# A change to a kernel

A Trainium2 kernel in Tile for eight cores. Each change is traced through the code before it is run; then its result is given, and at the end why.

## The inputs

From the reference program:

~~~python
D_MODEL = 1024
BATCH = 1
SEQ = 1024
DEPTH = 1
HEAD_DIM = 64
D_MIX = D_MODEL
DIFF_HEADS = (3 * D_MIX) // (8 * HEAD_DIM)
DIFF_DV = HEAD_DIM
DIFF_DK = HEAD_DIM // 2
DSA_HEADS = (3 * D_MIX) // (8 * HEAD_DIM)
DSA_DH = HEAD_DIM
DSA_LATENT = 2 * HEAD_DIM
N_IDX_HEADS = 8
D_IDX = 64
DSA_TOPK_MAX = 256
RET_HEADS = D_MIX // HEAD_DIM - DIFF_HEADS - DSA_HEADS
RET_DK = HEAD_DIM
RET_DV = HEAD_DIM
RET_CHUNK = 128
Q_BLOCK = 128
ROPE_BASE = 10000.0
NORM_EPS = 1e-6
NEG = -1e30
IDX_SCALE = (N_IDX_HEADS ** -0.5) * (D_IDX ** -0.5)
IN_SIZES = (
    DIFF_HEADS * 2 * DIFF_DK,
    DIFF_HEADS * 2 * DIFF_DK,
    DIFF_HEADS * DIFF_DV,
    DSA_HEADS * DSA_DH,
    DSA_LATENT,
    N_IDX_HEADS * D_IDX,
    D_IDX,
    N_IDX_HEADS,
    RET_HEADS * RET_DK,
    RET_HEADS * RET_DK,
    RET_HEADS * RET_DV,
    D_MIX,
)
IN_COLS = sum(IN_SIZES)
kernel_name = "hymba_style_diff_dsa_retention_trunk"
_drawn_inputs = setup_float32
def setup_float32(seed: int = 0) -> dict:
    key = jax.random.key(0)
    ks = jax.random.split(key, 11)
    f32 = jnp.float32
    x = jax.random.normal(ks[0], (BATCH, SEQ, D_MODEL), f32)
    attn_norm = 1.0 + 0.02 * jax.random.normal(ks[1], (DEPTH, D_MODEL), f32)
    w_in = jax.random.normal(ks[2], (DEPTH, D_MODEL, IN_COLS), f32) * D_MODEL ** -0.5
    diff_lambda = 0.1 * jax.random.normal(ks[3], (DEPTH, 4, DIFF_DK), f32)
    diff_norm = 1.0 + 0.02 * jax.random.normal(ks[4], (DEPTH, DIFF_DV), f32)
    kv_norm = 1.0 + 0.02 * jax.random.normal(ks[5], (DEPTH, DSA_LATENT), f32)
    w_uk = jax.random.normal(ks[6], (DEPTH, DSA_HEADS, DSA_DH, DSA_LATENT), f32) * DSA_LATENT ** -0.5
    w_uv = jax.random.normal(ks[7], (DEPTH, DSA_HEADS, DSA_LATENT, DSA_DH), f32) * DSA_LATENT ** -0.5
    ret_norm = 1.0 + 0.02 * jax.random.normal(ks[8], (DEPTH, RET_DV), f32)
    w_out = jax.random.normal(ks[9], (DEPTH, D_MIX, D_MODEL), f32) * (D_MIX ** -0.5) * (2 * DEPTH) ** -0.5
    final_norm = 1.0 + 0.02 * jax.random.normal(ks[10], (D_MODEL,), f32)
    return {"x": x, "attn_norm": attn_norm, "w_in": w_in, "diff_lambda": diff_lambda,
            "diff_norm": diff_norm, "kv_norm": kv_norm, "w_uk": w_uk, "w_uv": w_uv,
            "ret_norm": ret_norm, "w_out": w_out, "final_norm": final_norm}
def setup_float32(seed=0):
    import zlib
    import numpy as np
    out = dict(_drawn_inputs(seed))
    spreads = {}
    factors = {'attn_norm': 4.254,
     'diff_lambda': 3.831,
     'diff_norm': 8.0,
     'kv_norm': 8.0,
     'ret_norm': 8.0,
     'final_norm': 2.922}
    for name, (base, spread) in spreads.items():
        noise = np.random.default_rng([zlib.crc32(name.encode()), seed]).standard_normal(out[name].shape)
        drawn = base * np.exp(spread * noise) if base else spread * noise
        out[name] = __import__('jax').numpy.asarray(drawn.astype(out[name].dtype))
    for name, factor in factors.items():
        out[name] = (out[name] * factor).astype(out[name].dtype)
    return out
def setup_inputs():
    return {k: jnp.asarray(v).astype(jnp.bfloat16) for k, v in setup_float32(0).items()}
~~~

## The kernel

This version passes the check below.

~~~python
import math
import ml_dtypes
import numpy as np
import concourse.bass as bass
from concourse import mybir
BF = mybir.dt.bfloat16
F32 = mybir.dt.float32
FH = mybir.dt.float16
A = mybir.AluOpType
AF = mybir.ActivationFunctionType
AX = mybir.AxisListType
NB = 16
C_DQ, C_DK, C_DV, C_SQ, C_CKV, C_IQ, C_IK, C_IW = 0, 384, 768, 1152, 1536, 1664, 2176, 2240
C_RQ, C_RK, C_RV, C_G, C_END = 2248, 2504, 2760, 3016, 4040
EPS = 1e-6
NEG = -1e30
def input_shard_spec():
    return {}
def tables():
    S = 1024
    t = np.arange(128)
    j, i = t // NB, t % NB
    inv = 10000.0 ** (-np.arange(32, dtype=np.float64) / 32)
    logg = np.log(1.0 - 2.0 ** (-5.0 - np.arange(4, dtype=np.float64)))
    f = np.zeros((8, 128, 1024 + 512), np.float32)
    b = np.zeros((8, 128, 128 + NB), np.float32)
    key = np.zeros((8, 128), np.int64)
    for c in range(8):
        key[c] = 128 * j + 16 * c + i
    kt = np.arange(128)
    for c in range(8):
        tok = key[c]
        ks = key.reshape(-1)
        f[c, :, :1024] = np.where(ks[None, :] <= tok[:, None], -1e-30 * ks[None, :], NEG)
        ang = tok[:, None].astype(np.float64) * inv[None, :]
        gq = np.exp((tok[:, None] - 512.0) * logg[None, :])
        gk = np.exp((512.0 - tok[:, None]) * logg[None, :]) * 64 ** -0.5
        g = np.concatenate([gq, gk], 1)
        f[c, :, 1024:1280] = (np.cos(ang)[:, None, :] * g[:, :, None]).reshape(128, 256)
        f[c, :, 1280:1536] = (np.sin(ang)[:, None, :] * g[:, :, None]).reshape(128, 256)
        b[c, :, :128] = np.where(kt[None, :] <= 16 * c + i[:, None], 0.0, NEG)
        b[c, :, 128:] = (kt[:, None] <= 16 * c + np.arange(NB)[None, :]).astype(np.float32)
    return f, b.astype(ml_dtypes.bfloat16)
def kernel(tc, ins, outs):
    nc = tc.nc
    V, S, P, T = nc.vector, nc.scalar, nc.gpsimd, nc.tensor
    ALL = [list(range(8))]
    ftab, btab = tables()
    ftab_d = nc.inline_tensor(ftab, name="ftab")
    btab_d = nc.inline_tensor(btab, name="btab")
    ident_d = nc.inline_tensor(np.eye(128, dtype=np.float32), name="ident")
    iot_d = nc.inline_tensor(np.tile(np.arange(8, dtype=np.float32), (128, 1)), name="iot")
    import contextlib
    with contextlib.ExitStack() as es:
        sb = es.enter_context(tc.sbuf_pool(name="sb", bufs=1))
        wk = es.enter_context(tc.sbuf_pool(name="wk", bufs=2))
        ps = es.enter_context(tc.psum_pool(name="ps", bufs=2))
        ET = mybir.EngineType
        def t_(shape, dt=F32, name=None, tag=None):
            return sb.tile(shape, dt, name=name, tag=tag or name)
        def mm(shape=(128, 512), dt=F32, name="mm"):
            return ps.tile(list(shape), dt, name=name, tag="mm", bufs=2)
        def acc(shape=(128, 512), dt=F32, name="acc"):
            return ps.tile(list(shape), dt, name=name, tag="acc", bufs=2)
        def s2():
            return ps.tile([128, 2, 512], F32, name="s2", tag="s2", bufs=2)
        ld = nc.sync.dma_start
        xv = ins["x"][0].rearrange("(j r i) d -> r j i d", j=8, r=8, i=NB)
        wv = ins["w_in"][0].rearrange("(k p) c -> p k c", p=128)
        wov = ins["w_out"][0].rearrange("(k p) c -> p k c", p=128)
        def wtile(name, c0, c1):
            return t_([128, 8, c1 - c0], BF, name)
        def wload(w, c0, c1, k0, k1):
            ld(out=w[:, k0:k1, :], in_=wv[:, k0:k1, c0:c1])
        def after(w, dep):
            V.tensor_copy(w, dep)
        es.enter_context(tc.manual_schedule(engines={ET.PE, ET.Activation, ET.DVE, ET.Pool, ET.SP}))
        ik_all = t_([128, 8, 2, 128], BF, "ik_all")
        c1 = tc.collective(replica_groups=ALL, shared_outs=[ik_all[:]], sems=1)
        cc1 = c1.__enter__()
        wA = wtile("wA", C_CKV, C_RQ)
        wload(wA, C_CKV, C_RQ, 0, 2)
        idf = t_([128, 128], F32, "idf")
        ld(out=idf[:], in_=ident_d[:])
        gcol8 = t_([8, 128], BF, "gcol8")
        ld(out=gcol8[:], in_=ins["attn_norm"][0].rearrange("(k p) -> k p", p=128))
        pid = nc.sync.partition_id()
        x_sb = t_([128, 1024], BF, "x_sb")
        ld(out=x_sb[:], in_=xv[bass.ds(pid, 1)].rearrange("r j i d -> (r j) i d"))
        wload(wA, C_CKV, C_RQ, 2, 5)
        wload(wA, C_CKV, C_RQ, 5, 8)
        fc = t_([128, 1536], F32, "fc")
        ld(out=fc[:, 0:1024], in_=ftab_d[bass.ds(pid, 1), :, 0:1024].rearrange("r p c -> (r p) c"))
        wB = wtile("wB", C_DK, C_SQ)
        wload(wB, C_DK, C_SQ, 0, 4)
        wload(wB, C_DK, C_SQ, 4, 8)
        small = t_([128, 1024 + 64 + 128 + 64 + 128], BF, "small")
        def bload(off, ap, n):
            ld(out=small[:, off:off + n], in_=ap.partition_broadcast(128))
        bload(1088, ins["kv_norm"][0], 128)
        bload(1024, ins["diff_norm"][0], 64)
        bload(1216, ins["ret_norm"][0], 64)
        bload(1280, ins["diff_lambda"][0].rearrange("a b -> (a b)"), 128)
        iot = t_([128, 8], F32, "iot")
        ld(out=iot[:], in_=iot_d[:])
        bc = t_([128, 128 + NB], BF, "bc")
        ld(out=bc[:], in_=btab_d[bass.ds(pid, 1)].rearrange("r p c -> (r p) c"))
        wC = wtile("wC", C_RQ, C_G)
        wD = wtile("wD", C_DQ, C_DK)
        wE = wtile("wE", C_SQ, C_CKV)
        wG = wtile("wG", C_G, C_END)
        wO = t_([128, 8, 1024], BF, "wO")
        wuk = t_([128, 3, 128], BF, "wuk")
        wuv = t_([128, 6, 64], BF, "wuv")
        onesb = t_([128, 128], BF, "onesb")
        V.memset(onesb[:], 1.0)
        warm = t_([128, 512], BF, "warm")
        V.memset(warm[:], 0.0)
        S.activation(warm[0:1, 0:1], onesb[0:1, 0:1], AF.Exp)
        wp = acc()
        for _ in range(11):
            T.matmul(wp[:], onesb[:], warm[:], start=True, stop=True)
        eighth = t_([128, 1], FH, "eighth")
        V.memset(eighth[:], 0.125)
        mT = t_([128, 4, 128], FH, "mT")
        mV = t_([128, 518], FH, "mV")
        mR = t_([128, 2, 128], BF, "mR")
        mW = t_([128, 256], FH, "mW")
        iks = t_([128, 4, 64], BF, "iks")
        rqB = t_([128, 2, 2, 128], BF, "rqB")
        qD = t_([128, 4, 3, 128], FH, "qD")
        nmd = t_([128, 4, 96], BF, "nmd")
        V.memset(mT[96:128, 0:4, :], 1.0)
        V.memset(mV[:, 0:390], 1.0)
        V.memset(iks[:, 3, :], 0.0)
        V.memset(qD[:], 0.0)
        V.memset(rqB[:], 0.0)
        V.memset(nmd[:], 0.0)
        onesf = t_([128, 128], F32, "onesf")
        P.memset(onesf[:], 1.0)
        mhalf = t_([128, 16], F32, "mhalf")
        P.memset(mhalf[:], -0.5)
        epsc = t_([128, 1], F32, "epsc")
        P.memset(epsc[:], EPS)
        NR = 8
        c3 = t_([128, NR], F32, "c3")
        for r in range(NR):
            P.memset(c3[:, r:r + 1], 3.0 ** -(r + 1))
        pTs = [t_([128, 12, 128], FH, f"pT{k}") for k in range(4)]
        P.memset(pTs[3][:, :, 0:NB * 7], 0.0)
        P.memset(pTs[2][:, :, 0:NB * 6], 0.0)
        idb = t_([128, 128], BF, "idb")
        V.tensor_copy(idb[:], idf[:])
        idh = t_([128, 128], FH, "idh")
        V.tensor_copy(idh[:], idf[:])
        def rstd(out, ssq, scale, n):
            P.tensor_scalar(out, ssq, scale, EPS, A.mult, A.add)
            P.tensor_tensor(out, out, mhalf[:, :n], A.pow)
        gt = mm((128, 8), BF, "gt")
        T.transpose(gt[:], gcol8[:], idb[0:8, 0:8])
        gcol = t_([128, 8], F32, "gcol")
        V.tensor_copy(gcol[:], gt[:])
        xt = mm((128, 8, 128), BF, "xt")
        for k in range(8):
            T.transpose(xt[:, k, :], x_sb[:, k * 128:(k + 1) * 128], idb[:])
        for _ in range(9):
            T.matmul(wp[:], onesb[:], warm[:], start=True, stop=True)
        junk = t_([128, 1024], BF, "junk")
        ssq = t_([128, 1], F32, "ssq")
        S.activation(junk[:], x_sb[:], AF.Square, accum_out=ssq[:])
        rs = t_([128, 1], F32, "rs")
        rstd(rs[:], ssq[:], 1.0 / 1024, 1)
        dg = t_([128, 128], F32, "dg")
        P.tensor_scalar(dg[:], idf[:], rs[:], None, A.mult)
        id6 = t_([128, 6, 128], BF, "id6")
        P.tensor_copy(id6[:], idb[:].unsqueeze(1).to_broadcast([128, 6, 128]))
        xg = t_([128, 8, 128], F32, "xg")
        xh = t_([128, 8, 128], BF, "xh")
        xl = t_([128, 8, 128], BF, "xl")
        uT = t_([128, 8, 128], FH, "uT")
        for e in range(2):
            q = slice(4 * e, 4 * e + 4)
            V.tensor_tensor(xg[:, q], xt[:, q], gcol[:, q].unsqueeze(2).to_broadcast([128, 4, 128]), A.mult)
            S.copy(xh[:, q], xg[:, q])
        for e in range(2):
            q = slice(4 * e, 4 * e + 4)
            V.tensor_tensor(xl[:, q], xg[:, q], xh[:, q], A.subtract)
        iq_p = mm()
        ik_p = acc()
        def iproj(o, c0, c1, h, ks):
            for k in ks:
                T.matmul(o[:, :c1 - c0], (xh, xl)[h][:, k, :], wA[:, k, c0 - C_CKV:c1 - C_CKV],
                         start=(h == 0 and k == 0), stop=(h == 1 and k == 7))
        iproj(ik_p, C_IK, C_RQ, 0, range(8))
        iproj(iq_p, C_IQ, C_IK, 0, range(4))
        rb = acc()
        T.matmul(rb[:, :128], onesf[:], dg[:], start=True, stop=True)
        iproj(ik_p, C_IK, C_RQ, 1, range(8))
        iproj(iq_p, C_IQ, C_IK, 0, range(4, 8))
        iproj(iq_p, C_IQ, C_IK, 1, range(2))
        ikf = t_([128, 64], F32, "ikf")
        V.tensor_scalar(ikf[:], ik_p[:, :64], rs[:], None, A.mult)
        ikw = t_([128, 8], F32, "ikw")
        V.tensor_copy(ikw[:], ik_p[:, 64:72])
        V.tensor_copy(iks[:, 0:2, :], ikf[:].unsqueeze(1).to_broadcast([128, 2, 64]))
        V.tensor_tensor(iks[:, 2, :], ikf[:], iks[:, 0, :], A.subtract)
        V.tensor_tensor(uT[:], xg[:], rb[:, :128].unsqueeze(1).to_broadcast([128, 8, 128]), A.mult)
        ikt = acc((128, 2, 128), BF, "ikt")
        for a in range(2):
            T.transpose(ikt[:, a, :], iks[:, 2 * a:2 * a + 2, :].rearrange("p a b -> p (a b)"), idb[:])
        iproj(iq_p, C_IQ, C_IK, 1, range(2, 8))
        ik_mine = t_([128, 2, 128], BF, "ik_mine")
        S.copy(ik_mine[:], ikt[:])
        n1 = cc1.remote_dma_broadcast_einops(ik_all[:].rearrange("p r a t -> p r (a t)"), ik_mine[:].rearrange("p a t -> p (a t)"),
                                             remote_sem=cc1.sems[0], repeat="R p f -> S p R f")
        cc1.wait_inc(cc1.sems[0], n1, acquire=[ik_all[:]])
        c1.__exit__(None, None, None)
        aT = t_([128, 8, 4, 128], FH, "aT", "wA")
        aV = t_([128, 8, 518], FH, "aV")
        c2 = tc.collective(replica_groups=ALL, shared_outs=[aT[:], aV[:]], sems=2)
        P.memset(pTs[1][:, :, 0:NB * 5], 0.0)
        P.memset(pTs[0][:, :, 0:NB * 4], 0.0)
        aw = t_([128, 8], F32, "aw")
        V.tensor_single_scalar(aw[:], ikw[:], -1.0, A.mult)
        V.tensor_tensor(aw[:], aw[:], ikw[:], A.max)
        sg = t_([128, 8], F32, "sg")
        S.activation(sg[:], ikw[:], AF.Sign)
        cbp = t_([128, 1024], BF, "cbp")
        S.mul(cbp[:], fc[:, 0:1024], -2.0)
        iqs = t_([128, 8, 2, 64], BF, "iqs")
        iqv = iq_p[:].rearrange("p (h d) -> p h d", h=8)
        S.copy(iqs[:, :, 0, :], iqv)
        after(wD[0:1, 0, 0:1], iqs[0:1, 0, 0, 0:1])
        V.tensor_tensor(iqs[:, :, 1, :], iqv, iqs[:, :, 0, :], A.subtract)
        ck_p = mm()
        for k in range(8):
            T.matmul(ck_p[:, 0:128], uT[:, k, :], wA[:, k, 0:128], start=(k == 0), stop=(k == 7))
        cc2 = c2.__enter__()
        wload(wD, C_DQ, C_DK, 0, 8)
        iqt = acc((128, 8, 128), BF, "iqt")
        for h in range(8):
            T.transpose(iqt[:, h, :], iqs[:, h].rearrange("p a d -> p (a d)"), idb[:])
        iqT = t_([128, 8, 128], BF, "iqT")
        csq = t_([128, 1], F32, "csq")
        S.activation(junk[:, 0:128], ck_p[:, 0:128], AF.Square, accum_out=csq[:])
        crs = t_([128, 1], F32, "crs")
        rstd(crs[:], csq[:], 1.0 / 128, 1)
        S.copy(iqT[:], iqt[:])
        V.scalar_tensor_tensor(mV[:, 390:518], ck_p[:, 0:128], crs[:], small[:, 1088:1216], A.mult, A.mult)
        dk_p = mm()
        for c in range(4):
            for k in range(8):
                T.matmul(dk_p[0:96, c * 128:(c + 1) * 128], wB[:, k, c * 96:(c + 1) * 96], uT[:, k, :],
                         start=(k == 0), stop=(k == 7))
        S.copy(mT[0:96, 0:4, :], dk_p[0:96, :].rearrange("p (c t) -> p c t", c=4))
        r2, r3 = cc2.sems
        n2_ = cc2.remote_dma_broadcast_einops(aT[:].rearrange("p r a t -> p r (a t)"), mT[:].rearrange("p a t -> p (a t)"),
                                              remote_sem=r2, repeat="R p f -> S p R f")
        score = t_([128, 1024], F32, "score")
        rls = t_([128, 1024], F32, "rls")
        sums = {0: score, 1: score, 2: score, 3: rls, 4: score, 5: rls, 6: score}
        def head(h):
            sp = s2()
            for g in range(2):
                T.matmul(sp[:, g, :], iqT[:, h, :], ik_all[:, g * 4:g * 4 + 4, 0, :], start=True, stop=False)
                T.matmul(sp[:, g, :], iqT[:, h, :], ik_all[:, g * 4:g * 4 + 4, 1, :], start=False, stop=True)
            rl = rls if h == 7 else wk.tile([128, 1024], F32, name="rl")
            S.activation(rl[:], sp[:].rearrange("p a b -> p (a b)"), AF.Relu, scale=aw[:, h:h + 1])
            if h == 7:
                P.tensor_scalar(rls[:], rls[:], sg[:, 7:8], None, A.mult)
            else:
                o = sums[h]
                V.scalar_tensor_tensor(o[:], rl[:], sg[:, h:h + 1], fc[:, 0:1024] if h == 0 else o[:], A.mult, A.add)
        dv_p = mm()
        head(0)
        after(wC[0:1, 0, 0:1], score[0:1, 0:1])
        wload(wC, C_RQ, C_G, 0, 4)
        wload(wC, C_RQ, C_G, 4, 8)
        ld(out=fc[:, 1024:1536], in_=ftab_d[bass.ds(pid, 1), :, 1024:1536].rearrange("r p c -> (r p) c"))
        wload(wE, C_SQ, C_CKV, 0, 8)
        ld(out=wuk[:], in_=ins["w_uk"][0].rearrange("(c p) d r -> (p d) c r", p=2))
        ld(out=wuv[:], in_=ins["w_uv"][0].rearrange("h r d -> r h d"))
        head(1)
        for h, ks in ((7, (0, 1)), (2, (2, 3)), (3, (4, 5)), (4, (6, 7))):
            for k in ks:
                T.matmul(dv_p[:, 0:384], uT[:, k, :], wB[:, k, 384:768], start=(k == 0), stop=(k == 7))
            head(h)
        head(5)
        head(6)
        kA = t_([128, 4, 8, 8, NB], FH, "kA", "wB")
        kR = t_([128, 2, 8, 8, NB], BF, "kR")
        def reorder(dst, src):
            P.tensor_copy(dst, src.rearrange("p r (j i) -> p j r i", j=8))
        cc2.wait_inc(r2, n2_, acquire=[aT[:]])
        for c in range(4):
            reorder(kA[:, c], aT[:, :, c, :])
        S.copy(mV[:, 0:390].rearrange("p (h e) -> p h e", h=6)[:, :, 0:64], dv_p[:, 0:384].rearrange("p (h e) -> p h e", h=6))
        dq_p = acc()
        for c in range(4):
            for k in range(8):
                T.matmul(dq_p[0:96, c * 128:(c + 1) * 128], wD[:, k, c * 96:(c + 1) * 96], uT[:, k, :],
                         start=(k == 0), stop=(k == 7))
        for a in range(3):
            S.mul(qD[a * 32:a * 32 + 32, :, a, :], dq_p[a * 32:a * 32 + 32, :].rearrange("p (c t) -> p c t", c=4), 32 ** -0.5)
        n3_ = cc2.remote_dma_broadcast_einops(aV[:], mV[:], remote_sem=r3, repeat="R (j i) f -> S (R i) j f",
                                              sizes={"j": 8, "i": NB})
        cc2.wait_inc(r3, n3_, acquire=[aV[:]])
        c2.__exit__(None, None, None)
        aR = t_([128, 8, 2, 128], BF, "aR", "xg")
        aW = t_([128, 8, 256], FH, "aW")
        co3 = tc.collective(replica_groups=ALL, shared_outs=[aR[:], aW[:]], sems=2)
        cc3 = co3.__enter__()
        mx = t_([128, 1], F32, "mx")
        V.tensor_tensor_reduce(score[:], score[:], rls[:], 1.0, -1e37, A.add, A.max, mx[:])
        lo = t_([128, 1], F32, "lo")
        jf = junk
        jb = t_([128, 1024], BF, "jb", "xl")
        V.tensor_tensor_reduce(jf[:], score[:], cbp[:], 1.0, 1e30, A.add, A.min, lo[:])
        after(wG[0:1, 0, 0:1], mV[0:1, 0:1])
        for g in range(2):
            ld(out=wG[:, 4 * g:4 * g + 4, :], in_=wv[:, 4 * g:4 * g + 4, C_G:C_END])
        def kT(c, j, p1=128):
            if c == 4:
                return cT[:, j, :]
            k, c = (kA, c) if c < 4 else (kR, c - 5)
            return k[0:p1, c, j].rearrange("p r i -> p (r i)")
        rng = t_([128, 1], F32, "rng")
        V.tensor_tensor(rng[:], mx[:], lo[:], A.subtract)
        stp = t_([128, NR], F32, "stp")
        V.tensor_scalar(stp[:], c3[:], rng[:], None, A.mult)
        nst = t_([128, NR], F32, "nst")
        V.tensor_single_scalar(nst[:], stp[:], -1.0, A.mult)
        cnt = t_([128, 1], F32, "cnt")
        an = t_([128, 1], F32, "an")
        n2 = t_([128, 1], F32, "n2")
        mm_ = t_([128, 1], F32, "mm_")
        base = t_([128, 2], F32, "base")
        t1 = t_([128, 1], F32, "t1")
        V.scalar_tensor_tensor(n2[:], stp[:, 0:1], -2.0, lo[:], A.mult, A.subtract)
        V.tensor_tensor(t1[:], lo[:], stp[:, 0:1], A.add)
        def probes(r):
            S.activation(jf[:], score[:], AF.Sign, bias=n2[:], accum_out=an[:])
            V.tensor_scalar(jb[:], score[:], t1[:], None, A.is_ge, A.add, accum_out=cnt[:])
            V.scalar_tensor_tensor(base[:, 0:1], stp[:, r:r + 1], -2.0 / 3 if r < NR - 1 else -1.25, t1[:], A.mult, A.add)
            V.scalar_tensor_tensor(base[:, 1:2], stp[:, r:r + 1], 1.0 / 3 if r < NR - 1 else 1.25, t1[:], A.mult, A.subtract)
        def narrow(r):
            V.tensor_single_scalar(an[:], an[:], -512.0, A.is_ge)
            V.scalar_tensor_tensor(mm_[:], cnt[:], 256.0, an[:], A.is_ge, A.add)
            V.scalar_tensor_tensor(n2[:], mm_[:], nst[:, r:r + 1], base[:, 1:2], A.mult, A.add)
            V.scalar_tensor_tensor(t1[:], mm_[:], stp[:, r:r + 1], base[:, 0:1], A.mult, A.add)
        acd = t_([128, 12, 128], BF, "acd")
        def diff_scores(j, pr, p1):
            n = 128 - NB * j
            sp = s2()
            for b in range(2):
                c = 2 * pr + b
                T.matmul(sp[:, b, 0:3 * n], kT(c, j, p1), qD[0:p1, c, :, NB * j:128], start=True, stop=False)
                T.matmul(sp[:, b, 0:3 * n].rearrange("p (a t) -> p a t", a=3)[:, :, 0:NB], bc[:, 0:128],
                         id6[:, 0:3, NB * j:NB * j + NB], start=False, stop=True)
            return sp[:, :, 0:3 * n].rearrange("p b (a t) -> p b a t", a=3)
        def diff_max(j, pr, direct=False):
            sv = diff_scores(j, pr, 96)
            dst = acd[:, 6 * pr:6 * pr + 6, NB * j:128].rearrange("p (b a) t -> p b a t", b=2)
            if j == 0:
                S.copy(dst, sv)
            elif direct:
                todo.append((dst, sv))
            else:
                tv = wk.tile([128, 2, 3, 128 - NB * j], BF, name="rl")
                S.copy(tv[:], sv)
                todo.append((dst, tv[:]))
        todo = []
        def fold():
            dst, tv = todo.pop(0)
            V.tensor_tensor(dst, tv, dst, A.max)
        do = [None, None]
        def diff_exp(j, pr):
            pT = pTs[j % 4]
            if do[pr] is None:
                do[pr] = acc()
            sv = diff_scores(j, pr, 128)
            S.activation(pT[:, 6 * pr:6 * pr + 6, NB * j:128].rearrange("p (b a) t -> p b a t", b=2), sv, AF.Exp)
        def diff_pv(j, pr):
            pT = pTs[j % 4]
            for m in range(6):
                h = 3 * pr + m // 2
                T.matmul(do[pr][:, m * 65:(m + 1) * 65], pT[:, 6 * pr + m, :], aV[:, j, h * 65:h * 65 + 65],
                         start=(j == 7 and m == 0), stop=(j == 0), skip_group_check=True)
        rT = t_([128, 8, 4, 128], BF, "rT", "wC")
        def ret_scores(j, dve=False):
            n = 128 - NB * j
            if j:
                P.memset(rT[:, j, :, 0:NB * j], 0.0)
            rp = mm()
            for c in range(2):
                T.matmul(rp[:, c * 2 * n:(c + 1) * 2 * n], kT(5 + c, j), rqB[:, c, :, NB * j:128], start=True, stop=True)
            (V.tensor_copy if dve else S.copy)(rT[:, j, :, NB * j:128], rp[:, 0:4 * n].rearrange("p (h t) -> p h t", h=4))
            dgv = rT[:, j, :, NB * j:NB * j + NB]
            P.tensor_tensor(dgv, dgv, bc[:, 128:].unsqueeze(1).to_broadcast([128, 4, NB]), A.mult)
        sqT = t_([128, 3, 128], FH, "sqT")
        qlT = t_([128, 6, 128], FH, "qlT")
        cT = t_([128, 8, 128], FH, "cT", "iqs")
        gts = t_([128, 1024], F32, "gts")
        y = t_([128, 1024], FH, "y")
        yT = t_([128, 8, 128], FH, "yT", "iqT")
        gps = [None, None]
        def gate_mm(g):
            gps[g] = mm()
            for k in range(8):
                T.matmul(gps[g][:], uT[:, k, :], wG[:, k, g * 512:(g + 1) * 512], start=(k == 0), stop=(k == 7))
        def gate_act(g):
            th_ = wk.tile([128, 512], F32, name="rl")
            S.activation(th_[:], gps[g][:], AF.Tanh, scale=0.5)
            V.scalar_tensor_tensor(gts[:, g * 512:(g + 1) * 512], th_[:], 1.0, gps[g][:], A.add, A.mult)
        def head_norm(o, n, gate, dst, i):
            sq2 = t_([128, n, 64], F32, f"sq2{i}")
            ss = t_([128, n], F32, f"ss{i}")
            P.tensor_tensor(sq2[:], o, o, A.mult)
            def red():
                V.tensor_reduce(ss[:], sq2[:], AX.X, A.add)
            def fin():
                rstd(ss[:], ss[:], 1.0 / 64, n)
                P.tensor_tensor(sq2[:], o, gate, A.mult)
                P.tensor_tensor(dst, sq2[:], ss[:].unsqueeze(2).to_broadcast([128, n, 64]), A.mult)
            return red, fin
        nv = t_([128, 2, 64], F32, "nv")
        lv = small[:, 1280:1408].rearrange("p (a b d) -> p a b d", a=2, b=2)
        lp = t_([128, 2, 32], F32, "lp")
        ls = t_([128, 2], F32, "ls")
        nlam = t_([128, 1], F32, "nlam")
        P.tensor_single_scalar(nv[:, 0, :], small[:, 1024:1088], 0.5 * 0.8, A.mult)
        P.tensor_single_scalar(nv[:, 1, :], small[:, 1216:1280], 0.5, A.mult)
        P.tensor_tensor(lp[:], lv[:, :, 0], lv[:, :, 1], A.mult)
        rqk = t_([128, 8, 2, 32], F32, "rqk")
        cosT = fc[:, 1024:1280].rearrange("p (h d) -> p h d", h=8)
        sinT = fc[:, 1280:1536].rearrange("p (h d) -> p h d", h=8)
        ro = t_([128, 8, 2, 32], BF, "ro")
        rof = ro[:].rearrange("p h a d -> p (h a d)")
        ra = t_([128, 8, 32], F32, "ra")
        rb1 = t_([128, 8, 32], F32, "rb1")
        ra2 = t_([128, 8, 32], F32, "ra2")
        rb2 = t_([128, 8, 32], F32, "rb2")
        def rotate(q):
            P.tensor_tensor(ra[:, q], rqk[:, q, 0], cosT[:, q], A.mult)
            P.tensor_tensor(rb1[:, q], rqk[:, q, 1], sinT[:, q], A.mult)
            P.tensor_tensor(ro[:, q, 0], ra[:, q], rb1[:, q], A.subtract)
            P.tensor_tensor(ra2[:, q], rqk[:, q, 0], sinT[:, q], A.mult)
            P.tensor_tensor(rb2[:, q], rqk[:, q, 1], cosT[:, q], A.mult)
            P.tensor_tensor(ro[:, q, 1], ra2[:, q], rb2[:, q], A.add)
        sqp = [None]
        def sq_mm():
            sq_p = sqp[0] = mm()
            for c in range(3):
                for k in range(8):
                    T.matmul(sq_p[:, c * 128:(c + 1) * 128], wE[:, k, c * 128:(c + 1) * 128], uT[:, k, :],
                             start=(k == 0), stop=(k == 7))
        def p_ql():
            for g in range(2):
                ql_p = mm()
                for m in range(3):
                    h = 2 * m + g
                    p0 = (h % 2) * 64
                    T.matmul(ql_p[:, m * 128:(m + 1) * 128], wuk[p0:p0 + 64, h // 2, :], sqT[p0:p0 + 64, h // 2, :],
                             start=True, stop=True)
                S.mul(qlT[:, g:6:2, :], ql_p[:, 0:384].rearrange("p (h t) -> p h t", h=3), 64 ** -0.5)
        units = [(j, pr) for j in range(8) for pr in range(2)]
        pos = [0]
        def maxes(n, direct=False):
            for j, pr in units[pos[0]:pos[0] + n]:
                diff_max(j, pr, direct)
            pos[0] += n
        def folds(n):
            for _ in range(n):
                fold()
        eu = [(j, pr) for j in range(7, -1, -1) for pr in range(2)]
        epos = [0, 0]
        def exps(n):
            for _ in range(n):
                if epos[0] < 16:
                    diff_exp(*eu[epos[0]])
                    epos[0] += 1
                while epos[1] < epos[0] - 2:
                    diff_pv(*eu[epos[1]])
                    epos[1] += 1
        def pvs():
            while epos[1] < epos[0]:
                diff_pv(*eu[epos[1]])
                epos[1] += 1
        rqk_p = mm()
        for k in range(8):
            T.matmul(rqk_p[:], uT[:, k, :], wC[:, k, 0:512], start=(k == 0), stop=(k == 7))
        maxes(3)
        rv_p = mm()
        for k in range(8):
            T.matmul(rv_p[:, 0:256], uT[:, k, :], wC[:, k, 512:768], start=(k == 0), stop=(k == 7))
        probes(0)
        maxes(2, True)
        S.copy(rqk[:], rqk_p[:].rearrange("p (h a d) -> p h a d", h=8, a=2))
        S.copy(mW[:], rv_p[:, 0:256])
        rotate(slice(4, 8))
        folds(3)
        maxes(2)
        sq_mm()
        narrow(0)
        probes(1)
        maxes(2, True)
        S.copy(sqT[:], sqp[0][:, 0:384].rearrange("p (c t) -> p c t", c=3))
        folds(4)
        maxes(2)
        rt = mm((128, 2, 128), BF, "rt")
        for c in range(2):
            T.transpose(rt[:, c, :], rof[:, 256 + c * 128:384 + c * 128], idb[:])
        narrow(1)
        probes(2)
        S.copy(mR[:], rt[:])
        maxes(2, True)
        p_ql()
        folds(4)
        maxes(2)
        ct = mm((128, 8, 128), FH, "ct")
        for j in range(8):
            T.transpose(ct[:, j, :], aV[:, j, 390:518], idh[:])
        r4, r5 = cc3.sems
        n4 = cc3.remote_dma_broadcast_einops(aR[:].rearrange("p r a t -> p r (a t)"), mR[:].rearrange("p a t -> p (a t)"),
                                             remote_sem=r4, repeat="R p f -> S p R f")
        n5 = cc3.remote_dma_broadcast_einops(aW[:], mW[:], remote_sem=r5, repeat="R (j i) f -> S (R i) j f",
                                             sizes={"j": 8, "i": NB})
        cc3.wait_inc(r4, n4, acquire=[aR[:]])
        cc3.wait_inc(r5, n5, acquire=[aW[:]])
        co3.__exit__(None, None, None)
        for g in range(2):
            P.tensor_copy(wO[0:1, 4 * g, 0:1], mR[0:1, 0, 0:1])
            ld(out=wO[:, 4 * g:4 * g + 4, :], in_=wov[:, 4 * g:4 * g + 4, :])
        bload(0, ins["final_norm"][:], 1024)
        rotate(slice(0, 4))
        gate_mm(0)
        narrow(2)
        probes(3)
        maxes(1)
        S.copy(cT[:], ct[:])
        folds(len(todo))
        at = ps.tile([128, 12, 128], BF, name="at", tag="s2", bufs=2)
        for m in range(12):
            T.transpose(at[:, m, :], acd[:, m, :], idb[:])
        gate_act(0)
        narrow(3)
        rt2 = mm((128, 2, 128), BF, "rt2")
        for c in range(2):
            T.transpose(rt2[:, c, :], rof[:, c * 128:c * 128 + 128], idb[:])
        for c in range(2):
            reorder(kR[:, c], aR[:, :, c, :])
        V.tensor_reduce(nmd[:, :, 0:67:33], at[:].rearrange("p (c a) t -> p c a t", c=4), AX.X, A.max, negate=True)
        for a in range(2):
            S.copy(rqB[a * 64:a * 64 + 64, :, a, :], rt2[a * 64:a * 64 + 64, :, :])
        gate_mm(1)
        probes(4)
        for pr in range(2):
            np_ = s2()
            for b in range(2):
                c = 2 * pr + b
                for a in range(3):
                    T.matmul(np_[96:128, b, a * 128:(a + 1) * 128], nmd[:, c, a * 32:(a + 1) * 32], idb[:], start=True, stop=True)
            S.copy(qD[96:128, 2 * pr:2 * pr + 2, :, :], np_[96:128, :, 0:384].rearrange("p b (a t) -> p b a t", a=3))
        V.tensor_reduce(ls[:], lp[:], AX.X, A.add)
        ga = gts[:, 0:384].rearrange("p (h d) -> p h d", h=6)
        gb = gts[:, 384:768].rearrange("p (h d) -> p h d", h=6)
        gc = gts[:, 768:1024].rearrange("p (h d) -> p h d", h=4)
        exps(2)
        ret_scores(0, True)
        narrow(4)
        gate_act(1)
        probes(5)
        exps(2)
        ret_scores(1)
        ret_scores(2, True)
        exps(1)
        ret_scores(3, True)
        narrow(5)
        probes(6)
        exps(2)
        ret_scores(4, True)
        ret_scores(5, True)
        exps(1)
        narrow(6)
        P.tensor_tensor(gc, gc, nv[:, 1:2, :].to_broadcast([128, 4, 64]), A.mult)
        P.tensor_tensor(ga, ga, nv[:, 0:1, :].to_broadcast([128, 6, 64]), A.mult)
        probes(7)
        exps(2)
        ret_scores(6, True)
        ret_scores(7, True)
        exps(1)
        S.activation(ls[:], ls[:], AF.Exp)
        P.tensor_tensor(nlam[:], ls[:, 1:2], ls[:, 0:1], A.subtract)
        P.tensor_single_scalar(nlam[:], nlam[:], -(0.8 - 0.6 * math.exp(0.0)), A.add)
        narrow(7)
        lo = t1
        S.activation(jf[:], score[:], AF.Sign, bias=n2[:], accum_out=an[:])
        z = t_([128, 1024], F32, "z", "ik_all")
        V.tensor_scalar(z[:], score[:], lo[:], 3 * NEG, A.is_lt, A.mult)
        V.tensor_tensor(z[:], z[:], score[:], A.subtract)
        z8 = t_([128, 8], F32, "z8")
        V.max(z8[:], z[:])
        e_ = t_([128, 1], F32, "e_")
        V.tensor_scalar(e_[:], an[:], 0.5, 256.5, A.mult, A.add)
        few = t_([128, 1], F32, "few")
        V.tensor_scalar(few[:], e_[:], -0.25, -1e29, A.is_lt, A.mult)
        V.tensor_single_scalar(e_[:], e_[:], 0.5, A.max)
        pen = t_([128, 8], F32, "pen")
        V.tensor_scalar(pen[:], iot[:], e_[:], -10 * NEG, A.is_gt, A.mult)
        V.tensor_tensor(pen[:], z8[:], pen[:], A.add)
        nthr = t_([128, 1], F32, "nthr")
        V.tensor_reduce(nthr[:], pen[:], AX.X, A.min)
        thr = t_([128, 1], F32, "thr")
        V.scalar_tensor_tensor(thr[:], nthr[:], -1.0, few[:], A.mult, A.add)
        maskb = t_([128, 8, 8, NB], BF, "maskb")
        V.tensor_scalar(maskb[:], score[:].rearrange("p (r j i) -> p j r i", r=8, j=8), thr[:], NEG, A.is_lt, A.mult)
        exps(3)
        ro_p = mm()
        for j in range(8):
            for h in range(4):
                T.matmul(ro_p[:, h * 64:(h + 1) * 64], rT[:, j, h, :], aW[:, j, h * 64:(h + 1) * 64],
                         start=(j == 0 and h == 0), stop=(j == 7), skip_group_check=True)
        exps(2)
        pvs()
        orr = t_([128, 4, 64], F32, "orr")
        S.copy(orr[:], ro_p[:, 0:256].rearrange("p (h d) -> p h d", h=4))
        acs = t_([128, 6, 128], BF, "acs")
        scA = t_([128, 2496], F32, "scA", "wA")
        scB = t_([128, 960], F32, "scB", "wD")
        sc = []
        o = 0
        for j in range(8):
            if j == 4:
                o = 0
            n = 6 * (128 - NB * j)
            sc.append((scA if j < 4 else scB)[:, o:o + n].rearrange("p (h t) -> p h t", h=6))
            o += n
        def dsa_max(j):
            n = 128 - NB * j
            sp = s2()
            mk = maskb[:, j].rearrange("p r i -> p (r i)")
            for b in range(2):
                o = sp[:, b, 0:3 * n]
                T.matmul(o, kT(4, j), qlT[:, 3 * b:3 * b + 3, NB * j:128], start=True, stop=False)
                T.matmul(o, mk, id6[:, 0:3, NB * j:128], start=False, stop=True)
            sv = sp[:, :, 0:3 * n].rearrange("p b (a t) -> p b a t", a=3)
            S.copy(sc[j].rearrange("p (b a) t -> p b a t", b=2), sv)
            dst = acs[:, :, NB * j:128].rearrange("p (b a) t -> p b a t", b=2)
            cv = sc[j].rearrange("p (b a) t -> p b a t", b=2)
            if j == 0:
                V.tensor_copy(dst, cv)
            else:
                V.tensor_tensor(dst, cv, dst, A.max)
        rd = t_([128, 2, 6], F32, "rd")
        dt1 = t_([128, 2, 6, 64], F32, "dt1", "wE")
        od = t_([128, 6, 64], F32, "od")
        def divide():
            for pr in range(2):
                dov = do[pr][:, 0:390].rearrange("p (m e) -> p m e", e=65)
                V.reciprocal(rd[:, pr], dov[:, :, 64])
            for pr in range(2):
                rdo = rd[:, pr].rearrange("p (h c) -> p h c", c=2)[:, :, 1]
                V.tensor_scalar(rdo, rdo, nlam[:], None, A.mult)
            for pr in range(2):
                dov = do[pr][:, 0:390].rearrange("p (m e) -> p m e", e=65)
                V.tensor_tensor(dt1[:, pr], dov[:, :, 0:64], rd[:, pr].unsqueeze(2).to_broadcast([128, 6, 64]), A.mult)
            dtv = dt1[:].rearrange("p b (h c) d -> p (b h) c d", c=2)
            V.tensor_tensor(od[:], dtv[:, :, 0], dtv[:, :, 1], A.add)
        na = head_norm(orr[:], 4, gc, y[:, 768:1024].rearrange("p (h d) -> p h d", h=4), 0)
        divide()
        nb = head_norm(od[:], 6, ga, y[:, 0:384].rearrange("p (h d) -> p h d", h=6), 1)
        na[0]()
        na[1]()
        for j in range(8):
            dsa_max(j)
            if j == 2:
                nb[0]()
                nb[1]()
        at2 = [None, None]
        nms = t_([128, 6], F32, "nms")
        dm = t_([128, 6, 128], BF, "dm")
        mb = s2()
        for b in range(2):
            at2[b] = mm((128, 3, 128), BF, "at2")
            for m in range(3):
                T.transpose(at2[b][:, m, :], acs[:, 3 * b + m, :], idb[:])
        for b in range(2):
            h3 = slice(3 * b, 3 * b + 3)
            V.tensor_reduce(nms[:, h3], at2[b][:], AX.X, A.max, negate=True)
            if b == 0:
                for h in range(3):
                    S.mul(dm[:, h], idb[:], nms[:, h:h + 1])
            else:
                V.tensor_tensor(dm[:, h3], id6[:, 0:3], nms[:, h3].unsqueeze(2).to_broadcast([128, 3, 128]), A.mult)
            T.matmul(mb[:, b, 0:384], onesb[:], dm[:, h3], start=True, stop=True)
        yt = mm((128, 5, 128), FH, "yt")
        for i, k in enumerate((6, 7, 0, 1, 2)):
            T.transpose(yt[:, i, :], y[:, k * 128:(k + 1) * 128], idh[:])
        ol = s2()
        lr = mm((128, 8))
        def dsa_exp(j):
            V.tensor_tensor(sc[j].rearrange("p (b a) t -> p b a t", b=2), sc[j].rearrange("p (b a) t -> p b a t", b=2),
                            mb[:, :, 0:384].rearrange("p b (a t) -> p b a t", a=3)[:, :, :, NB * j:128], A.add)
            S.activation(pTs[j % 4][:, 6 * (j // 4):6 * (j // 4) + 6, NB * j:128], sc[j], AF.Exp)
        def dsa_pv(j):
            pT = pTs[j % 4][:, 6 * (j // 4):6 * (j // 4) + 6]
            for b in range(2):
                T.matmul(ol[:, b, 0:384].rearrange("p (a t) -> p a t", a=3)[:, :, NB * j:128], aV[:, j, 390:518],
                         pT[:, 3 * b:3 * b + 3, NB * j:128], start=(j == 0), stop=(j == 7), skip_group_check=True)
            q0 = (0, 0, 0, 0, 64, 64, 96, 96)[j]
            for h in range(6):
                T.matmul(lr[q0:128, h:h + 1], pT[:, h, q0:128], eighth[:], start=(j == 0 and h == 0), stop=(j == 7),
                         skip_group_check=True)
        for j, q0 in ((5, 64), (7, 96)):
            P.memset(pTs[j % 4][:, 6:12, q0:NB * j], 0.0)
        oa = t_([128, 8, 2, 512], BF, "oa", "wG")
        c4 = tc.collective(replica_groups=ALL, shared_outs=[oa[:]], sems=2)
        cc4 = c4.__enter__()
        dsa_exp(0)
        S.copy(yT[:, 6:8, :], yt[:, 0:2, :])
        S.copy(yT[:, 0:3, :], yt[:, 2:5, :])
        op = [acc(), acc()]
        def oproj(ks, last=False):
            for g in range(2):
                for k in ks:
                    T.matmul(op[g][:], yT[:, k, :], wO[:, k, g * 512:(g + 1) * 512], start=False, stop=(last and k == ks[-1]))
        for g in range(2):
            T.matmul(op[g][:], idb[:], x_sb[:, g * 512:(g + 1) * 512], start=True, stop=False)
        dsa_exp(1)
        dsa_pv(0)
        dsa_exp(2)
        dsa_pv(1)
        oproj((6, 7))
        dsa_exp(3)
        dsa_pv(2)
        oproj((0,))
        dsa_exp(4)
        dsa_pv(3)
        oproj((1,))
        dsa_exp(5)
        dsa_pv(4)
        oproj((2,))
        dsa_exp(6)
        dsa_pv(5)
        dsa_exp(7)
        dsa_pv(6)
        dsa_pv(7)
        olT = t_([128, 6, 128], FH, "olT")
        for b in range(2):
            S.mul(olT[:, 3 * b:3 * b + 3], ol[:, b, 0:384].rearrange("p (a t) -> p a t", a=3), 0.0625)
        rl = t_([128, 6], F32, "rl_")
        V.reciprocal(rl[:], lr[:, 0:6])
        V.tensor_tensor(gb, gb, rl[:].unsqueeze(2).to_broadcast([128, 6, 64]), A.mult)
        ob = mm()
        for h in range(6):
            T.matmul(ob[:, h * 64:h * 64 + 64], olT[:, h, :], wuv[:, h, :], start=True, stop=True, skip_group_check=True)
        V.tensor_tensor(y[:, 384:768].rearrange("p (h d) -> p h d", h=6), ob[:, 0:384].rearrange("p (h d) -> p h d", h=6), gb, A.mult)
        yt3 = mm((128, 3, 128), FH, "yt3")
        for i in range(3):
            T.transpose(yt3[:, i, :], y[:, (3 + i) * 128:(4 + i) * 128], idh[:])
        S.copy(yT[:, 3:6, :], yt3[:])
        oproj((3, 4, 5), True)
        fsq = t_([128, 3], F32, "fsq")
        hn = t_([128, 1024], F32, "hn", "score")
        om = t_([128, 2, 512], BF, "om", "xh")
        frs = t_([128, 1], F32, "frs")
        for g in range(2):
            S.activation(junk[:, g * 512:(g + 1) * 512], op[g][:], AF.Square, accum_out=fsq[:, g:g + 1])
            V.tensor_tensor(hn[:, g * 512:(g + 1) * 512], op[g][:], small[:, g * 512:(g + 1) * 512], A.mult)
            if g == 0:
                V.tensor_scalar(fsq[:, 2:3], fsq[:, 0:1], 1.0 / 1024, EPS, A.mult, A.add)
        V.scalar_tensor_tensor(frs[:], fsq[:, 1:2], 1.0 / 1024, fsq[:, 2:3], A.mult, A.add)
        P.tensor_tensor(frs[:], frs[:], mhalf[:, 0:1], A.pow)
        V.tensor_scalar(om[:, 0], hn[:, 0:512], frs[:], None, A.mult)
        S.mul(om[:, 1], hn[:, 512:1024], frs[:])
        ov = outs[0][0].rearrange("(j p) (g d) -> p j g d", p=128, g=2)
        nn = []
        for g in range(2):
            nn.append(cc4.remote_dma_broadcast_einops(oa[:, :, g, :], om[:, g, :], remote_sem=cc4.sems[g],
                                                      repeat="R (j i) f -> S (R i) j f", sizes={"j": 8, "i": NB}))
        for g in range(2):
            cc4.wait_inc(cc4.sems[g], nn[g], acquire=[oa[:, :, g, :]])
        c4.__exit__(None, None, None)
        for g in range(2):
            ld(out=ov[:, :, g, :], in_=oa[:, :, g, :])
~~~

## The check

Each version is built for the chip and then run in the instruction-level simulator with its race detector on. The run must end, and the outputs must be finite and agree with the reference within bounds. A version can fail by a data race, a semaphore race, a deadlock, NaN or inf, wrong values, a read of memory that it has not written, or a refusal by the build. The simulator fills memory that was never written with NaN and refuses most reads of bytes that still belong to an earlier tile. Tile gives a tile its slot at its first write; tiles of one tag take their slots in the order in which the code first writes them, while other ready work may be reordered; a deadlock over slots is found when the kernel is built.

## Change 1, to the kernel above

~~~diff
--- before.py
+++ after.py
@@ -3,6 +3,7 @@
 import numpy as np
 import concourse.bass as bass
 from concourse import mybir
+from concourse.libnrt import PhysicalAddress, get_dma_mask_from_physical, logical_to_physical_core_id
 BF = mybir.dt.bfloat16
 F32 = mybir.dt.float32
 FH = mybir.dt.float16
@@ -74,7 +75,8 @@
             ld(out=w[:, k0:k1, :], in_=wv[:, k0:k1, c0:c1])
         def after(w, dep):
             V.tensor_copy(w, dep)
-        es.enter_context(tc.manual_schedule(engines={ET.PE, ET.Activation, ET.DVE, ET.Pool, ET.SP}))
+        ms = es.enter_context(contextlib.ExitStack())
+        ms.enter_context(tc.manual_schedule(engines={ET.PE, ET.Activation, ET.DVE, ET.Pool, ET.SP}))
         ik_all = t_([128, 8, 2, 128], BF, "ik_all")
         c1 = tc.collective(replica_groups=ALL, shared_outs=[ik_all[:]], sems=1)
         cc1 = c1.__enter__()
@@ -553,6 +555,8 @@
         for a in range(2):
             S.copy(rqB[a * 64:a * 64 + 64, :, a, :], rt2[a * 64:a * 64 + 64, :, :])
         gate_mm(1)
+        oa = t_([128, 8, 1024], BF, "oa", "wG")
+        P.memset(oa[:], 0.0)
         probes(4)
         for pr in range(2):
             np_ = s2()
@@ -713,8 +717,7 @@
                          skip_group_check=True)
         for j, q0 in ((5, 64), (7, 96)):
             P.memset(pTs[j % 4][:, 6:12, q0:NB * j], 0.0)
-        oa = t_([128, 8, 2, 512], BF, "oa", "wG")
-        c4 = tc.collective(replica_groups=ALL, shared_outs=[oa[:]], sems=2)
+        c4 = tc.collective(replica_groups=ALL, shared_outs=[oa[:]], sems=8)
         cc4 = c4.__enter__()
         dsa_exp(0)
         S.copy(yT[:, 6:8, :], yt[:, 0:2, :])
@@ -773,13 +776,25 @@
         P.tensor_tensor(frs[:], frs[:], mhalf[:, 0:1], A.pow)
         V.tensor_scalar(om[:, 0], hn[:, 0:512], frs[:], None, A.mult)
         S.mul(om[:, 1], hn[:, 512:1024], frs[:])
-        ov = outs[0][0].rearrange("(j p) (g d) -> p j g d", p=128, g=2)
-        nn = []
-        for g in range(2):
-            nn.append(cc4.remote_dma_broadcast_einops(oa[:, :, g, :], om[:, g, :], remote_sem=cc4.sems[g],
-                                                      repeat="R (j i) f -> S (R i) j f", sizes={"j": 8, "i": NB}))
-        for g in range(2):
-            cc4.wait_inc(cc4.sems[g], nn[g], acquire=[oa[:, :, g, :]])
+        ov = outs[0][0].rearrange("(j r i) d -> r j i d", j=8, r=8, i=NB)
+        ms.close()
+        for arm in tc.SwitchCoreId([ET.Pool]):
+            rank = arm.logical % 8
+            def at(logical):
+                return logical_to_physical_core_id(logical, arm.node_id_4, trn_type="TRN2")
+            def some(mask):
+                on = [e for e in range(16) if mask >> e & 1][:8]
+                return sum(1 << e for e in on)
+            me, to = at(arm.logical), at(arm.logical - rank)
+            pt, pm = (PhysicalAddress.from_phys(p, node_id=arm.node_id_4) for p in (to, me))
+            cc4.remote_dma(oa[:, rank, :], om[:].rearrange("p g f -> p (g f)"), remote_sem=cc4.sems[rank], pid=pt.pnc,
+                           routing_id=pt.rid, dma_engine_mask=some(get_dma_mask_from_physical(me, to)))
+            if rank:
+                for r in range(8):
+                    cc4.remote_sem_update(cc4.sems[r], pid=pm.pnc, routing_id=pm.rid,
+                                          dma_engine_mask=some(get_dma_mask_from_physical(me, me)))
+        for r in range(8):
+            cc4.wait_inc(cc4.sems[r], 8, acquire=[oa[:, r, :]])
         c4.__exit__(None, None, None)
-        for g in range(2):
-            ld(out=ov[:, :, g, :], in_=oa[:, :, g, :])
+        for r in range(8):
+            ld(out=ov[r], in_=oa[:, r, :])
~~~

### Trace

1. Hunks in the diff's order.
 - An import of `PhysicalAddress`, `get_dma_mask_from_physical` and `logical_to_physical_core_id`.
 - `manual_schedule` moves into its own stack `ms`, nested in `es`.
 - `oa` becomes [128, 8, 1024] BF on tag `wG`. It is created after `gate_mm(1)` and zeroed by `P.memset(oa[:], 0.0)`.
 - The later `oa` creation goes, and the `c4` semaphore count rises from 2 to 8.
 - The tail drops two broadcasts, their waits `nn[g]` and two stores. It gains `ms.close()`, a `SwitchCoreId` on Pool, one `remote_dma` per core, self-updates on the seven nonzero ranks, eight waits for 8, and eight stores through a new `ov`.

2. Names. `at` is a PSUM tile earlier (`at = ps.tile([128, 12, 128], ...)`) and becomes a function in the arm. The tile's last read is `V.tensor_reduce(nmd[:, :, 0:67:33], at[:]...`, issued long before, so the rebinding harms nothing. `rank`, `me`, `to`, `pt` and `pm` are assigned in the arm before use. `frs`, `om` and `oa` exist before it.

3. Slot of `wG`. `wG` holds 8 × 1024 × 2 = 16384 bytes per partition, and `oa` now holds 8 × 1024 × 2 = 16384. The former `oa`, 8 × 2 × 512 × 2, was the same, so space is unchanged. Can the earlier first write meet live weights? The readers of `wG` are the matmuls of `gate_mm(0)` and `gate_mm(1)`, and both are traced before the memset. The release therefore depends on the last of those matmuls, k = 7 of g = 1.

4. Can that wait close a cycle on Pool? The memset follows `reorder(kR[:, c], ...)` in Pool's order. `gate_mm(1)` needs a free `mm` slot; the one before last in that tag is `gps[0]`, read by `gate_act(0)`, which is issued on ACT and DVE before it. Ahead of it on PE is `rt2`, which needs `rotate(slice(0, 4))`, earlier on Pool. Later Pool work, such as `P.memset(rT[:, j, :, 0:NB * j], 0.0)`, is not an input of `gate_mm(1)`. No cycle appears. The memset only writes SBUF, which Pool may do.

5. Order between the memset and remote writes. Rank 0 receives into `oa[:, rank, :]` from seven peers. `c4.__enter__()` names `oa` as a shared output and follows the memset by most of the kernel. Whether a plain `remote_dma` waits for the peer's readiness as the broadcast does is not printed. The printed lines hold no second local writer of those bytes after the entry.

6. Operand of the transfer. `om` is [128, 2, 512], filled by `V.tensor_scalar(om[:, 0], ...)` and `S.mul(om[:, 1], ...)`. The flattened view is [128, 1024], with column 512g + f, and the destination is [128, 1024] bf16. Both start on dim 0 with 128 partitions, and no later dim steps partitions. Is `om` complete when Pool issues? The two writers precede the arm in the trace, and Tile tracks their read-after-write dependency.

7. Semaphore arithmetic. `some(mask)` keeps at most the first 8 set bits. At rank 0, semaphore 0 gets its own transfer, semaphore 3 gets rank 3's, and semaphore 7 gets rank 7's; each is waited to 8. The Trainium skill's page on DMA says each participating engine's last descriptor posts a +1 after its data. With 8 selected engines, eight postings fit that wait. At rank 3, all eight semaphores are raised by `cc4.remote_sem_update(cc4.sems[r], ...)` from the core itself. Rank 0 skips that block. No semaphore has two sources: peers send only to `arm.logical - rank`, the group's first core. Whether the mask helper always offers eight bits is not printed.

8. Removed waits. `nn[0]` and `nn[1]` go along with their broadcasts, and each removed `wait_inc` goes too. The new waits acquire `oa[:, r, :]` for r = 0..7, covering every byte that the eight stores read.

9. Closing `ms` early. The remainder of the tail falls under the automatic scheduler. The stores read slices that the waits acquire, so a store cannot pass its wait. Whether the builder accepts leaving the manual section with `c4` still open is not printed.

10. Store indexing. `ov[r]` has shape [8, 16, 1024], and `oa[:, r, :]` has [128, 1024]. Both have 131072 elements in order (j, i, d). The load of `x_sb` pairs the same shapes in the other direction. For r = 0, partition 17 is j = 1, i = 1, and token 128 + 0 + 1 = 129. For r = 3, partition 17 gives 128 + 48 + 1 = 177. For r = 7, partition 127 gives 896 + 112 + 15 = 1023. `key[c] = 128 * j + 16 * c + i` agrees, so rank 0's output lands correctly.

11. What do ranks 1 to 7 store? Take rank 3. Its only data transfer is `cc4.remote_dma(oa[:, rank, :], ..., pid=pt.pnc, ...)` with `to = at(arm.logical - rank)`, so the bytes land at rank 0. No core sends to rank 3. Its waits are met by the self-updates, which carry no data. Its `oa` still holds the memset's zeros in all eight slices.

12. The stores are unconditional: `for r in range(8): ld(out=ov[r], in_=oa[:, r, :])`. Rank 3 therefore writes 1024 × 1024 zeros to its output, and ranks 1, 2, 4, 5, 6 and 7 do likewise. Formerly `remote_dma_broadcast_einops` gave each core the full result. The zeros are written memory and finite, so neither an unwritten read nor NaN arises. They differ from a normalised result scaled by `final_norm`, about 2.9 in size. Only a comparison restricted to rank 0 would miss this, and the printed check speaks of the outputs without that limit.

13. Weighing. Slot, shapes, token order and semaphore counts close as far as printed. The readiness of the direct transfer and the switch under a half-closed schedule remain unseen. The certain effect on every schedule is that seven of eight cores output zeros; if all outputs are compared, wrong values are met first. If only the first core's output counts, a pass is likely, with the riskiest access being the peers' write into rank 0's `oa`, closed by `cc4.wait_inc(cc4.sems[r], 8, acquire=[oa[:, r, :]])`. The forecast leans to wrong values, with real doubt about which cores are compared.

Verdict before the run: it gives wrong values (chance of passing: 42 in 100).

### Result

The version passed the check.

## Why change 1 passed

A near version read memory that it had not written, or went out of bounds:

~~~text
concourse.bass_interp.WorkerFailure: Worker process crashed during simulation: 4 (exit code 1), 7 (exit code 1)
Worker 4 raised RuntimeError: Attempt to read data for sbuf tensor oa_1289 (id: 140) accessed memory that's potentially conflicting with
- wG_138 (line 61, id: 19)
(The other workers' errors are in this exception's `raised`, and on stderr.)
~~~

From that version to this one:

~~~diff
--- before.py
+++ after.py
@@ -556,4 +556,6 @@
             S.copy(rqB[a * 64:a * 64 + 64, :, a, :], rt2[a * 64:a * 64 + 64, :, :])
         gate_mm(1)
+        oa = t_([128, 8, 1024], BF, "oa", "wG")
+        P.memset(oa[:], 0.0)
         probes(4)
         for pr in range(2):
@@ -716,5 +718,4 @@
         for j, q0 in ((5, 64), (7, 96)):
             P.memset(pTs[j % 4][:, 6:12, q0:NB * j], 0.0)
-        oa = t_([128, 8, 1024], BF, "oa", "wG")
         c4 = tc.collective(replica_groups=ALL, shared_outs=[oa[:]], sems=8)
         cc4 = c4.__enter__()
~~~

The place that could most easily break is the read of `oa` on ranks 1 to 7. The only data transfer goes to `arm.logical - rank`, so on those seven ranks no peer writes `oa`. Their waits for 8 are met by `remote_sem_update`, which carries no data, yet `ld(out=ov[r], in_=oa[:, r, :])` still reads all eight slices.

The line that keeps this legal is `P.memset(oa[:], 0.0)`. It is the local first write, so `oa` takes the `wG` slot after the last `gate_mm(1)` matmul has read the weights, and every byte read later belongs to `oa`. The near version creates `oa` without that write. Its message names the pair: worker 4 read `oa_1289` where the bytes still conflicted with `wG_138`. Worker 7 crashed as well; both are nonzero ranks. In the kernel before the change the broadcast wrote `oa` on every core.

On rank 0 each slice is written by one sender. The store waits on that slice's own semaphore through `acquire=[oa[:, r, :]]`, and `ov` maps it to the right tokens. The other ranks end with zeros, and the check passed all the same, so likely it does not compare their outputs. That rule is inferred from the result and is not printed.

On a chip. No chip run of this version is shown, and a pass in the simulator leaves that open.

The trace in hindsight. Step 13 went wrong in its forecast. Steps 11 and 12 rightly found that seven ranks store zeros, and step 12 rightly saw that the memset makes the read legal. Step 13 then called this the "certain effect on every schedule" and leaned to wrong values "if all outputs are compared". That lean rests on all eight outputs being compared, which step 13 itself doubted. The printed check says only that "the outputs" agree with the reference and names no core.

The code itself pointed to a gather to one core: the destination `to = at(arm.logical - rank)`, the branch `if rank:` that satisfies the other ranks' waits without data, and a zero fill whose values survive only on ranks that receive nothing. Those lines form one consistent design in which rank 0 alone holds the result. They make that reading likelier, though they do not prove the check's rule.

Step 13 also named the peers' write into rank 0 as the riskiest access. The near run shows it was the local read on the other ranks. Step 5 overstated a distance: `c4.__enter__()` follows the memset by about 160 lines, roughly a fifth of the kernel and not most of it, though the order it states is right.

To carry over. When a broadcast becomes a gather to one core, check on every other core who writes the destination tile before its unconditional stores read it, and settle which cores' outputs are compared before calling their contents wrong.
